# Moving one pair of layer-1 modulation units out of the layer-0 MLP loop and into the layer-1 mixer schedule

A Trainium2 kernel in raw Bass, reviewed for correctness before it was run.

## The reference

~~~python
import math
import jax, jax.numpy as jnp
from jax import lax
import numpy as np
D_MODEL = 1024
BATCH = 1
SEQ = 256
DEPTH = 2
HEAD_DIM = 64
N_HEADS_A = 4
N_HEADS_B = 4
N_HEADS_C = 4
N_HEADS_D = 4
WA = N_HEADS_A * HEAD_DIM
WB = N_HEADS_B * HEAD_DIM
WC = N_HEADS_C * HEAD_DIM
WD = N_HEADS_D * HEAD_DIM
MIX_WIDTH = WA + WB + WC + WD
DIFF_HALF = HEAD_DIM // 2
Q_BLOCK = 128
MOBA_BLOCK = 256
MOBA_TOPK = 3
DSA_Q_RANK = 128
DSA_KV_RANK = 128
IDX_HEADS = 4
IDX_DIM = 64
DSA_TOPK_MAX = 256
T5_BUCKETS = 32
T5_MAX_DIST = 128
N_BIAS_HEADS = N_HEADS_A + N_HEADS_B + N_HEADS_D
D_FF = 2816
CONV_WIDTH = 3
EPS = 1e-6
NEG = -1e30
SPLIT_SIZES = (WA, WA, WA,
               WB, WB, WB,
               WC, WC, WC, N_HEADS_C, WC,
               DSA_Q_RANK, DSA_KV_RANK, IDX_DIM, IDX_HEADS)
IN_COLS = sum(SPLIT_SIZES)
kernel_name = "hybrid_parallel_heads_diff_moba_fox_dsa_convffn"
def _rms_norm(x, gain=None):
    xf = x.astype(jnp.float32)
    y = xf * lax.rsqrt(jnp.mean(xf * xf, axis=-1, keepdims=True) + EPS)
    if gain is not None:
        y = y * gain.astype(jnp.float32)
    return y.astype(x.dtype)
def _t5_bucket(dist):
    max_exact = T5_BUCKETS // 2
    d = jnp.maximum(dist, 0)
    ratio = jnp.maximum(d, 1).astype(jnp.float32) / max_exact
    large = max_exact + (jnp.log(ratio) / math.log(T5_MAX_DIST / max_exact)
                         * (T5_BUCKETS - max_exact)).astype(jnp.int32)
    large = jnp.minimum(large, T5_BUCKETS - 1)
    return jnp.where(d < max_exact, d, large)
def _sweep(block_fn, n_blocks):
    out = lax.map(block_fn, jnp.arange(n_blocks))
    nb, b, qb, h, d = out.shape
    return out.transpose(1, 0, 2, 3, 4).reshape(b, nb * qb, h, d)
def _diff_attention(q, k, v, lam, subln_gain, lambda_init, tab):
    S = v.shape[1]
    scale = DIFF_HALF ** -0.5
    kpos = jnp.arange(S)
    def block(i):
        q0 = i * Q_BLOCK
        qb = lax.dynamic_slice_in_dim(q, q0, Q_BLOCK, axis=1)
        dist = (q0 + jnp.arange(Q_BLOCK))[:, None] - kpos[None, :]
        bias = tab[:, _t5_bucket(dist)]
        logits = jnp.einsum('bqhcd,bkhcd->bchqk', qb, k).astype(jnp.float32) * scale + bias
        logits = jnp.where(dist >= 0, logits, NEG)
        p = jax.nn.softmax(logits, axis=-1)
        attn = p[:, 0] - lam * p[:, 1]
        return jnp.einsum('bhqk,bkhd->bqhd', attn.astype(v.dtype), v)
    o = _sweep(block, S // Q_BLOCK)
    return _rms_norm(o, subln_gain) * (1.0 - lambda_init)
def _moba_attention(q, k, v, tab):
    B, S, H, dh = q.shape
    scale = dh ** -0.5
    nb = -(-S // MOBA_BLOCK)
    kk = min(MOBA_TOPK, nb)
    pad = nb * MOBA_BLOCK - S
    kpad = jnp.pad(k, ((0, 0), (0, pad), (0, 0), (0, 0)))
    vpad = jnp.pad(v, ((0, 0), (0, pad), (0, 0), (0, 0)))
    kbh = kpad.reshape(B, nb, MOBA_BLOCK, H, dh).transpose(0, 3, 1, 2, 4)
    vbh = vpad.reshape(B, nb, MOBA_BLOCK, H, dh).transpose(0, 3, 1, 2, 4)
    kmean = jnp.mean(kbh.astype(jnp.float32), axis=3).astype(k.dtype)
    bi = jnp.arange(B)[:, None, None, None]
    hi = jnp.arange(H)[None, None, :, None]
    hi5 = jnp.arange(H)[None, None, :, None, None]
    blk_ids = jnp.arange(nb)
    in_blk = jnp.arange(MOBA_BLOCK)
    def block(i):
        q0 = i * Q_BLOCK
        qb = lax.dynamic_slice_in_dim(q, q0, Q_BLOCK, axis=1)
        qpos = q0 + jnp.arange(Q_BLOCK)
        cur = q0 // MOBA_BLOCK
        gate = jnp.einsum('bqhd,bhnd->bqhn', qb, kmean).astype(jnp.float32)
        gate = jnp.where(blk_ids < cur, gate, NEG)
        _, sel = lax.top_k(gate, kk)
        sel_valid = sel < cur
        ksel = kbh[bi, hi, sel]
        vsel = vbh[bi, hi, sel]
        s_sel = jnp.einsum('bqhd,bqhnkd->bqhnk', qb, ksel).astype(jnp.float32) * scale
        kpos_sel = sel[..., None] * MOBA_BLOCK + in_blk
        dist_sel = qpos[None, :, None, None, None] - kpos_sel
        s_sel = s_sel + tab[hi5, _t5_bucket(dist_sel)]
        s_sel = jnp.where(sel_valid[..., None], s_sel, NEG)
        k_own = lax.dynamic_slice_in_dim(kpad, cur * MOBA_BLOCK, MOBA_BLOCK, axis=1)
        v_own = lax.dynamic_slice_in_dim(vpad, cur * MOBA_BLOCK, MOBA_BLOCK, axis=1)
        dist_own = qpos[:, None] - (cur * MOBA_BLOCK + in_blk)[None, :]
        s_own = jnp.einsum('bqhd,bkhd->bqhk', qb, k_own).astype(jnp.float32) * scale
        s_own = s_own + tab[:, _t5_bucket(dist_own)].transpose(1, 0, 2)[None]
        s_own = jnp.where(dist_own[None, :, None, :] >= 0, s_own, NEG)
        logits = jnp.concatenate([s_sel.reshape(B, Q_BLOCK, H, kk * MOBA_BLOCK), s_own], axis=-1)
        p = jax.nn.softmax(logits, axis=-1).astype(v.dtype)
        p_sel = p[..., :kk * MOBA_BLOCK].reshape(B, Q_BLOCK, H, kk, MOBA_BLOCK)
        p_own = p[..., kk * MOBA_BLOCK:]
        return (jnp.einsum('bqhnk,bqhnkd->bqhd', p_sel, vsel)
                + jnp.einsum('bqhk,bkhd->bqhd', p_own, v_own))
    return _sweep(block, S // Q_BLOCK)
def _forgetting_attention(q, k, v, f_logit):
    S = q.shape[1]
    scale = HEAD_DIM ** -0.5
    cf = jnp.cumsum(jax.nn.log_sigmoid(f_logit.astype(jnp.float32)), axis=1).transpose(0, 2, 1)
    kpos = jnp.arange(S)
    def block(i):
        q0 = i * Q_BLOCK
        qb = lax.dynamic_slice_in_dim(q, q0, Q_BLOCK, axis=1)
        cq = lax.dynamic_slice_in_dim(cf, q0, Q_BLOCK, axis=2)
        dist = (q0 + jnp.arange(Q_BLOCK))[:, None] - kpos[None, :]
        logits = (jnp.einsum('bqhd,bkhd->bhqk', qb, k).astype(jnp.float32) * scale
                  + cq[..., None] - cf[:, :, None, :])
        logits = jnp.where(dist >= 0, logits, NEG)
        p = jax.nn.softmax(logits, axis=-1)
        return jnp.einsum('bhqk,bkhd->bqhd', p.astype(v.dtype), v)
    return _sweep(block, S // Q_BLOCK)
def _dsa_attention(q, k, v, q_idx, k_idx, w_idx, tab):
    B, S, H, dh = q.shape
    scale = dh ** -0.5
    topk = min(DSA_TOPK_MAX, S // 4)
    kpos = jnp.arange(S)
    def block(i):
        q0 = i * Q_BLOCK
        qpos = q0 + jnp.arange(Q_BLOCK)
        qb = lax.dynamic_slice_in_dim(q, q0, Q_BLOCK, axis=1)
        qi = lax.dynamic_slice_in_dim(q_idx, q0, Q_BLOCK, axis=1)
        wi = lax.dynamic_slice_in_dim(w_idx, q0, Q_BLOCK, axis=1)
        score = jnp.einsum('bqhd,bkd->bqhk', qi, k_idx).astype(jnp.float32) * IDX_DIM ** -0.5
        score = jnp.einsum('bqhk,bqh->bqk', jax.nn.relu(score), wi.astype(jnp.float32))
        score = jnp.where((qpos[:, None] >= kpos[None, :])[None], score, NEG)
        _, sel = lax.top_k(score, topk)
        valid = sel <= qpos[None, :, None]
        ksel = jax.vmap(lambda kb, ib: kb[ib])(k, sel)
        vsel = jax.vmap(lambda vb, ib: vb[ib])(v, sel)
        s = jnp.einsum('bqhd,bqkhd->bqhk', qb, ksel).astype(jnp.float32) * scale
        dist = qpos[None, :, None] - sel
        s = s + tab[:, _t5_bucket(dist)].transpose(1, 2, 0, 3)
        s = jnp.where(valid[:, :, None, :], s, NEG)
        p = jax.nn.softmax(s, axis=-1).astype(v.dtype)
        return jnp.einsum('bqhk,bqkhd->bqhd', p, vsel)
    return _sweep(block, S // Q_BLOCK)
def _causal_depthwise_conv(u, w, b):
    C = u.shape[-1]
    out = lax.conv_general_dilated(u, w[:, None, :].astype(u.dtype), window_strides=(1,),
                                   padding=[(CONV_WIDTH - 1, 0)],
                                   dimension_numbers=('NWC', 'WIO', 'NWC'),
                                   feature_group_count=C)
    return out + b
def _conv_glu_ffn(h, w_up, conv_w, conv_b, w_down):
    u = _causal_depthwise_conv(h @ w_up, conv_w, conv_b)
    gate, val = jnp.split(u, 2, axis=-1)
    return (jax.nn.silu(gate) * val) @ w_down
def setup_inputs(seed: int = 0) -> dict:
    key = jax.random.key(seed)
    ks = jax.random.split(key, 20)
    f32 = jnp.float32
    def nrm(k, shape, scale):
        return jax.random.normal(k, shape, f32) * scale
    return {
        "x": nrm(ks[0], (BATCH, SEQ, D_MODEL), 1.0),
        "c": nrm(ks[1], (BATCH, D_MODEL), 1.0),
        "w_ada": nrm(ks[2], (DEPTH, D_MODEL, 6 * D_MODEL), D_MODEL ** -0.5),
        "b_ada": nrm(ks[3], (DEPTH, 6 * D_MODEL), 0.02),
        "norm1_gain": 1.0 + nrm(ks[4], (DEPTH, D_MODEL), 0.02),
        "w_in": nrm(ks[5], (DEPTH, D_MODEL, IN_COLS), D_MODEL ** -0.5),
        "f_bias": 2.0 + nrm(ks[6], (DEPTH, N_HEADS_C), 0.5),
        "diff_lambda": nrm(ks[7], (DEPTH, 4, DIFF_HALF), 0.1),
        "diff_subln_gain": 1.0 + nrm(ks[8], (DEPTH, HEAD_DIM), 0.02),
        "w_dq_up": nrm(ks[9], (DEPTH, DSA_Q_RANK, WD), DSA_Q_RANK ** -0.5),
        "w_didx_q": nrm(ks[10], (DEPTH, DSA_Q_RANK, IDX_HEADS * IDX_DIM), DSA_Q_RANK ** -0.5),
        "w_dkv_up": nrm(ks[11], (DEPTH, DSA_KV_RANK, 2 * WD), DSA_KV_RANK ** -0.5),
        "w_out": nrm(ks[12], (DEPTH, MIX_WIDTH, D_MODEL), MIX_WIDTH ** -0.5),
        "t5_table": nrm(ks[13], (T5_BUCKETS, N_BIAS_HEADS), 0.5),
        "norm2_gain": 1.0 + nrm(ks[14], (DEPTH, D_MODEL), 0.02),
        "w_ffn_up": nrm(ks[15], (DEPTH, D_MODEL, 2 * D_FF), D_MODEL ** -0.5),
        "ffn_conv_w": nrm(ks[16], (DEPTH, CONV_WIDTH, 2 * D_FF), CONV_WIDTH ** -0.5),
        "ffn_conv_b": nrm(ks[17], (DEPTH, 2 * D_FF), 0.02),
        "w_ffn_down": nrm(ks[18], (DEPTH, D_FF, D_MODEL), D_FF ** -0.5),
        "final_gain": 1.0 + nrm(ks[19], (D_MODEL,), 0.02),
    }
def reference(x, c, w_ada, b_ada, norm1_gain, w_in, f_bias, diff_lambda, diff_subln_gain,
              w_dq_up, w_didx_q, w_dkv_up, w_out, t5_table, norm2_gain, w_ffn_up,
              ffn_conv_w, ffn_conv_b, w_ffn_down, final_gain):
    B, S, _ = x.shape
    split_points = np.cumsum(SPLIT_SIZES)[:-1].tolist()
    tab_a = t5_table[:, :N_HEADS_A].T
    tab_b = t5_table[:, N_HEADS_A:N_HEADS_A + N_HEADS_B].T
    tab_d = t5_table[:, N_HEADS_A + N_HEADS_B:].T
    cond = jax.nn.silu(c)
    def heads(t, n):
        return t.reshape(B, S, n, HEAD_DIM)
    for l in range(DEPTH):
        mod = cond @ w_ada[l] + b_ada[l]
        sh1, sc1, g1, sh2, sc2, g2 = [m[:, None, :] for m in jnp.split(mod, 6, axis=-1)]
        h = _rms_norm(x, norm1_gain[l]) * (1.0 + sc1) + sh1
        proj = h @ w_in[l]
        (qa, ka, va, qb, kb, vb, qc, kc, vc, fc, gc,
         qlat, kvlat, kidx, widx) = jnp.split(proj, split_points, axis=-1)
        lambda_init = 0.8 - 0.6 * math.exp(-0.3 * l)
        lq1, lk1, lq2, lk2 = diff_lambda[l]
        lam = jnp.exp(jnp.sum(lq1 * lk1)) - jnp.exp(jnp.sum(lq2 * lk2)) + lambda_init
        o_a = _diff_attention(qa.reshape(B, S, N_HEADS_A, 2, DIFF_HALF),
                              ka.reshape(B, S, N_HEADS_A, 2, DIFF_HALF),
                              heads(va, N_HEADS_A), lam, diff_subln_gain[l], lambda_init, tab_a)
        o_b = _moba_attention(heads(qb, N_HEADS_B), heads(kb, N_HEADS_B), heads(vb, N_HEADS_B), tab_b)
        o_c = _forgetting_attention(heads(qc, N_HEADS_C), heads(kc, N_HEADS_C), heads(vc, N_HEADS_C),
                                    fc + f_bias[l])
        o_c = o_c.reshape(B, S, WC) * jax.nn.sigmoid(gc)
        q_lat = _rms_norm(qlat)
        kv_lat = _rms_norm(kvlat)
        q_d = heads(q_lat @ w_dq_up[l], N_HEADS_D)
        q_i = (q_lat @ w_didx_q[l]).reshape(B, S, IDX_HEADS, IDX_DIM)
        k_d, v_d = jnp.split(kv_lat @ w_dkv_up[l], 2, axis=-1)
        o_d = _dsa_attention(q_d, heads(k_d, N_HEADS_D), heads(v_d, N_HEADS_D), q_i, kidx,
                             widx * IDX_HEADS ** -0.5, tab_d)
        o = jnp.concatenate([o_a.reshape(B, S, WA), o_b.reshape(B, S, WB), o_c,
                             o_d.reshape(B, S, WD)], axis=-1)
        x = x + g1 * (o @ w_out[l])
        h = _rms_norm(x, norm2_gain[l]) * (1.0 + sc2) + sh2
        x = x + g2 * _conv_glu_ffn(h, w_ffn_up[l], ffn_conv_w[l], ffn_conv_b[l], w_ffn_down[l])
    return _rms_norm(x, final_gain)
_drawn_inputs = setup_inputs
def setup_inputs(seed=0):
    import zlib
    import numpy as np
    out = dict(_drawn_inputs(seed))
    spreads = {}
    factors = {'norm1_gain': 4.199,
     'diff_lambda': 3.941,
     'diff_subln_gain': 7.942,
     'norm2_gain': 2.919,
     'ffn_conv_b': 3.515,
     'final_gain': 2.887}
    for name, (base, spread) in spreads.items():
        noise = np.random.default_rng([zlib.crc32(name.encode()), seed]).standard_normal(out[name].shape)
        drawn = base * np.exp(spread * noise) if base else spread * noise
        out[name] = __import__('jax').numpy.asarray(drawn.astype(out[name].dtype))
    for name, factor in factors.items():
        out[name] = (out[name] * factor).astype(out[name].dtype)
    return out
~~~

## The kernel before

This version passed the check below.

Parts that the change does not touch are left out, as marked.

~~~python
import math
from contextlib import ExitStack
import concourse.bass as bass
import numpy as np
from concourse import mybir
F32 = mybir.dt.float32
F32R = mybir.dt.float32r
ACT = mybir.ActivationFunctionType
ALU = mybir.AluOpType
AX = mybir.AxisListType
P = 128
EPS = 1e-6
BIG = 1e30
TAKEN = -3e38
D_MODEL, SEQ, DEPTH, D_FF = 1024, 256, 2, 2816
HEAD, HALF, HEADS = 64, 32, 4
GROUP = HEADS * HEAD
KT = D_MODEL // P
TT = SEQ // P
UC = 256
FT = D_FF // P
STEPS = FT // 2
BUCKETS, T5_MAX = 32, 128
TOPK = min(256, SEQ // 4)
REPEAT = 32
C_FC = 9 * GROUP
IN_COLS = C_FC + HEADS + GROUP + 2 * P + HEAD + HEADS
TAIL = IN_COLS - C_FC
T_GC, T_LAT = HEADS, HEADS + GROUP
T_KIDX = T_LAT + 2 * P
T_WIDX = T_KIDX + HEAD
IN_UNITS = [("tail", 512, TAIL - 512), ("tail", 256, 256), ("tail", 0, 256)]
NARROW = TAIL - 512
IN_UNITS += [(what, g, UC) for g in range(3) for what in "qkv"]
NI = len(IN_UNITS)
NO = D_MODEL // UC
PER_LAYER = NI + NO + 3 * STEPS
RAW = 3
MAPS = [(0, h, c) for h in range(4) for c in range(2)] + [(g, h, 0) for g in (1, 3, 2) for h in range(4)]
TURNS = [0, 1, 3, 2]
OUT_K = [k for g in TURNS for k in (2 * g, 2 * g + 1)]
NM = len(MAPS)
SCALE = [HALF ** -0.5, HEAD ** -0.5, HEAD ** -0.5, HEAD ** -0.5]
V_BADA, V_N1, V_N2, V_CB = 0, 48, 56, 64
V_W0, V_W1 = 128, 128 + 2 * FT
V_W2, V_FIN = 256, 256 + 2 * FT
VROWS = [64 + 2 * FT, 4 * FT, 2 * FT + KT]
def bucket_rows():
    y = np.arange(384)
    dist = SEQ - 1 - y
    exact = BUCKETS // 2
    d = np.maximum(dist, 0)
    ratio = np.maximum(d, 1).astype(np.float32) / np.float32(exact)
    large = exact + (np.log(ratio) / np.float32(math.log(T5_MAX / exact)) * np.float32(BUCKETS - exact)).astype(np.int32)
    bucket = np.where(d < exact, d, np.minimum(large, BUCKETS - 1))
    rows = np.zeros((BUCKETS + 1, 384), np.float32)
    rows[bucket, y] = dist >= 0
    rows[BUCKETS] = dist < 0
    return rows
NA = 6 * D_MODEL // UC
SETUP_ADA = NA // 3
PAIR_TO = NA - 4
PAIR_FROM = [SETUP_ADA, PAIR_TO]
GAP_PAIRS = {1: [(0, PAIR_TO), (0, PAIR_TO + 2)], 2: [(1, PAIR_TO - 4), (1, PAIR_TO - 2)],
             3: [(1, PAIR_TO), (1, PAIR_TO + 2)]}
GAP_BANKS = {1: (5, 6), 2: (3, 2), 3: (5, 6)}
GAP_BANK = {p: b for n in GAP_PAIRS for p, b in zip(GAP_PAIRS[n], GAP_BANKS[n])}
MLP_STEPS = [tuple(range(1, 9)), ()]
LAG = 2
def mlp_ada(l, j):
    if j not in MLP_STEPS[l]:
        return []
    first = 2 * MLP_STEPS[l].index(j)
    return [("ada", l + 1, u) for u in (first, first + 1)]
def gap_units(n):
    return [("ada", l, u + half) for l, u in GAP_PAIRS.get(n, []) for half in range(2)]
def pair_units(l, u):
    return (u // 2, u // 2 + SETUP_ADA // 2) if l == 0 and u < SETUP_ADA else (u, u + 1)
def direct_units():
    units = [("ada", 0, u) for first in range(0, SETUP_ADA, 2) for u in pair_units(0, first)]
    for l in range(DEPTH):
        for e in layer_schedule(l):
            if e[0] == "latents":
                units.append(("dsa", l, 0))
            elif e[0] == "pair":
                units += [("ada", e[1], e[2]), ("ada", e[1], e[2] + 1)]
        units += gap_units(2 * l + 1)
        for j in range(STEPS):
            units += mlp_ada(l, j)
        units += gap_units(2 * l + 2)
    return units
def layer_schedule(l):
    s = []
    pairs = [("pair", l, u) for u in range(PAIR_FROM[l], PAIR_TO, 2)]
    late = list(pairs)
    gap = GAP_PAIRS.get(2 * l, [])
    choose = [("choose", r) for r in range(TOPK // 8)]
    scored, turned = [], []
    at = [0]
    def values(ms):
        for m in ms:
            s.append(("values", m))
            if m % 4 == 3:
                s.append(("heads", m // 4))
            if m == 7:
                s.append(("subln", 0))
            if m == 9:
                s.append(("subln_end", 0))
    def maps(n):
        nonlocal scored, turned
        s.extend(("probs", m) for m in scored)
        values(turned)
        turned = scored
        scored = list(range(at[0], min(at[0] + n, NM)))
        at[0] += len(scored)
        if scored:
            s.append(("scores", scored[0]))
        for m in scored:
            s.append(("softmax", m))
    def split(i):
        s.extend([("split_hi", i), ("split_lo", i)])
    def choice():
        s.append(choose.pop(0))
    def pair():
        if late:
            s.append(late[0])
    def pair_turn():
        if late:
            s.append(("pair_turn",) + late.pop(0)[1:])
    if l == 0:
        s += [("unit", 0, 6, KT), ("evac", 0), ("split_hi", 3), ("unit", 1, 6, KT), ("evac", 1), ("unit", 2, 6, KT),
              ("evac", 2), ("narrow", 0), ("split_lo", 3), ("latents_norm", 0), ("split_hi", 4), ("split_lo", 4),
              ("forget", 0), ("unit", 3, 0, KT), ("evac", 3), ("latents", 0), ("split_hi", 5), ("split_lo", 5)]
    else:
        for k in range(KT):
            s += [("unit", 0, k, k + 1), ("unit", 1, k, k + 1)]
        s += [("evac", 0), ("evac", 1), ("narrow", 0)]
        s += [("split_hi", 3), ("latents_norm", 0), ("split_lo", 3), ("unit", 2, 0, 4)]
        s += [("pair_turn",) + p for p in gap[0:1]]
        s += [("unit", 2, 4, KT), ("evac", 2), ("latents", 0)]
        s += [("pair_turn",) + p for p in gap[1:2]]
        s += [("split_hi", 4), ("split_lo", 4)]
        s += [("split_hi", 5), ("split_lo", 5), ("forget", 0)]
        s += [("unit", 3, 0, KT), ("evac", 3), ("latents_up", 0)]
    def first_half(i):
        s.append(("unit", i, 0, KT // 2))
    def second_half(i):
        s.extend([("unit", i, KT // 2, KT), ("evac", i)])
    if l:
        split(6)
    first_half(4)
    if l == 0:
        s.append(("latents_up", 0))
        split(6)
    second_half(4)
    s += [("index", 0), ("index", 1), ("forget_up", 0), ("index", 2), ("index", 3)]
    split(7)
    first_half(5)
    maps(2)
    second_half(5)
    s.append(("split_hi", 8))
    maps(2)
    s.append(("split_lo", 8))
    choice()
    first_half(6)
    pair()
    choice()
    second_half(6)
    pair_turn()
    s.append(("split_hi", 9))
    maps(2)
    s.append(("split_lo", 9))
    choice()
    first_half(7)
    if l == 0:
        pair()
    maps(2)
    choice()
    second_half(7)
    if l == 0:
        pair_turn()
    s.append(("split_hi", 10))
    maps(2)
    s.append(("split_lo", 10))
    choice()
    first_half(8)
    pair()
    choice()
    second_half(8)
    pair_turn()
    s.append(("split_hi", 11))
    maps(2)
    s.append(("split_lo", 11))
    choice()
    choice()
    first_half(9)
    pair()
    second_half(9)
    pair_turn()
    s.append(("split_hi", NI))
    maps(2)
    s.append(("split_lo", NI))
    first_half(10)
    if l == 0:
        pair()
    maps(2)
    second_half(10)
    if l == 0:
        pair_turn()
    s.append(("split_hi", NI + 1))
    maps(2)
    s.append(("split_lo", NI + 1))
    first_half(11)
    maps(2)
    s.append(("turn", 0))
    second_half(11)
    s.append(("split_hi", NI + 2))
    s += [("probs", m) for m in scored]
    s += [("unit", NI, 0, 2), ("turn", 1), ("split_lo", NI + 2)]
    values(turned)
    s += [("unit", NI + 1, 0, 2), ("turn", 2)]
    values(scored)
    pair()
    s += [("unit", NI, 2, 4), ("unit", NI + 1, 2, 4)]
    pair_turn()
    s += [("unit", NI, 4, 6), ("turn", 3), ("unit", NI + 1, 4, 6), ("unit", NI + 2, 0, 3)]
    assert not late and not choose and at[0] == NM
    for i, k0 in ((NI, 6), (NI + 1, 6), (NI + 2, 3), (NI + 3, 0)):
        s.append(("unit", i, k0, KT))
        if i + RAW < NI + NO + 2:
            s.append(("split_hi", i + RAW))
        s.append(("resid", i - NI))
        if i + RAW < NI + NO + 2:
            s.append(("split_lo", i + RAW))
    s.append(("mean", NO - 1))
    return s
def trunk(nc, x, c, w_ada, b_ada, norm1_gain, w_in, f_bias, diff_lambda, diff_subln_gain, w_dq_up,
          w_didx_q, w_dkv_up, w_out, t5_table, norm2_gain, w_ffn_up, ffn_conv_w, ffn_conv_b,
          w_ffn_down, final_gain, buckets, out):
    DIRECT = direct_units()
    DSLOTS = 4
    direct_at = {u: a for a, u in enumerate(DIRECT)}
    schedules = [layer_schedule(l) for l in range(DEPTH)]
    lam_init = [0.8 - 0.6 * math.exp(-0.3 * l) for l in range(DEPTH)]
    with ExitStack() as ctx:
        def sb(name, shape, dt=F32):
            return ctx.enter_context(nc.sbuf_tensor(name, shape, dt))
        def sem(name):
            return ctx.enter_context(nc.semaphore(name))
        bank = [ctx.enter_context(nc.psum_tensor(f"bank{i}", [P, 512], F32)) for i in range(8)]
        raw = [sb(f"raw{i}", [P, KT * UC]) for i in range(RAW)]
        w_hi = [sb(f"w_hi{i}", [P, KT * UC], F32R) for i in range(RAW)]
        w_lo = [sb(f"w_lo{i}", [P, KT * UC], F32R) for i in range(RAW)]
        direct = [sb(f"direct{i}", [P, KT * UC]) for i in range(DSLOTS)]
        xT = sb("xT", [P, KT, SEQ])
        act_hi = sb("act_hi", [P, KT, SEQ], F32R)
        act_lo = sb("act_lo", [P, KT, SEQ], F32R)
        mlp_hi = sb("mlp_hi", [P, 2, SEQ], F32R)
        mlp_lo = sb("mlp_lo", [P, 2, SEQ], F32R)
        qkT = sb("qkT", [P, 4, 2, 2, SEQ])
        qiT = sb("qiT", [P, 2, SEQ])
        kiT = sb("kiT", [P, SEQ])
        v_sb = sb("v_sb", [P, 4, TT, GROUP])
        tail = sb("tail", [P, TT, TAIL])
        bias = sb("bias", [P, 3 * HEADS, SEQ])
        own_bias = sb("own_bias", [P, HEADS, 3, P])
        chosen_bias = sb("chosen_bias", [P, HEADS, 3, P])
        work = sb("work", [P, 6 * 384])
# ... lines 269 to 300 left out
        toeplitz = nc.dram_tensor("toeplitz", (3 * HEADS, REPEAT, 384), F32, kind="Internal").ap()
# ... lines 302 to 432 left out
        def pair_bank(l, u):
            if l == 0 and u < SETUP_ADA:
                return bank[(6, 5)[u // 2 % 2]]
            return bank[GAP_BANK.get((l, u), 7)]
# ... lines 437 to 455 left out
        pair_no, sum_no = {}, {}
        for u in range(0, SETUP_ADA, 2):
            pair_no[(0, u)] = len(pair_no)
        for l in range(DEPTH):
            for e in schedules[l]:
                if e[0] == "pair":
                    pair_no[e[1:]] = len(pair_no)
            for p in GAP_PAIRS.get(2 * l + 1, []):
                pair_no[p] = len(pair_no)
            for j in range(STEPS):
                for e in mlp_ada(l, j):
                    sum_no[e[1:]] = len(sum_no)
            for p in GAP_PAIRS.get(2 * l + 2, []):
                pair_no[p] = len(pair_no)
        scaled_no = {k: n for n, k in enumerate(k for k in sum_no if k[1] % 2)}
# ... lines 471 to 475 left out
        SC = HEADS + NM
# ... lines 477 to 482 left out
        NT = len(turn_order)
# ... lines 484 to 711 left out
        def _(pe):
# ... lines 713 to 729 left out
            def ada(l, u):
                free = max(u - 2, 0) if l == 0 and u < SETUP_ADA else ada_no(l, u)
                for half in range(2):
                    ada_half(l, u, half, free)
# ... lines 734 to 738 left out
            def ada_columns(l, u, n):
# ... lines 740 to 745 left out
                turned[0] = ada_no(l, u + n)
            turned = [SETUP_ADA]
            def mean_part(n, tiles):
                for k in tiles:
# ... lines 750 to 773 left out
            def mean_square(n):
                (first, second) = GAP_PAIRS[n]
                free = ada_no(*first)
                mean_early(n)
# ... lines 778 to 890 left out
            for l in range(DEPTH):
# ... lines 892 to 1037 left out
                up_first()
                pairs = GAP_PAIRS[norm + 1]
                ada_turn(*pairs[0])
                for j in range(1, STEPS):
# ... lines 1042 to 1060 left out
        def _(act):
# ... lines 1062 to 1118 left out
            for l in range(DEPTH):
# ... lines 1120 to 1123 left out
                for e in schedules[l]:
# ... lines 1125 to 1127 left out
                    elif st == "narrow":
                        act.wait_ge(narrow_turned, l + 1)
                        nc.scalar.activation(tail[:, :, TAIL - NARROW:TAIL], bank[6][:, 0:TT * NARROW].rearrange(
                            "p (t n) -> p t n", t=TT), ACT.Copy).then_inc(narrow_read, 1)
                    elif st == "pair" or (st == "pair_turn" and tuple(e[1:]) in GAP_BANK):
                        take_rows(e[1], e[2])
                    elif st == "evac":
# ... lines 1135 to 1221 left out
                modulated(2 * l + 1, l, 3 * KT)
                take_rows(*GAP_PAIRS[2 * l + 1][0])
                def last_tap(j, which):
                    o = which if j == 0 else 3 * j - 1 + which
# ... lines 1226 to 1233 left out
                for j in range(STEPS):
# ... lines 1235 to 1237 left out
                    if j == 0:
                        take_rows(*GAP_PAIRS[2 * l + 1][1])
                    split_hi(first + (3 * j + 3 if j < STEPS - 1 else 3 * STEPS - 1))
                    last_tap(j, 1)
# ... lines 1242 to 1262 left out
        def _(dve):
# ... lines 1264 to 1351 left out
            for l in range(DEPTH):
# ... lines 1353 to 1357 left out
                for e in schedules[l]:
# ... lines 1359 to 1487 left out
                    elif st == "resid":
                        if i == 0:
                            wait_mod(NA * l + PAIR_TO)
                            amplitudes(l, 1)
                        if i == NO - 1:
# ... lines 1493 to 1516 left out
                for j in range(STEPS):
# ... lines 1518 to 1520 left out
                    if j < 2:
                        take_mod(*GAP_PAIRS[2 * l + 1][j])
                    for e in mlp_ada(l, j - LAG - 1)[:1]:
                        take_columns(e[1], e[2], 2)
# ... lines 1525 to 1534 left out
                for e in mlp_ada(l, STEPS - 1 - LAG)[:1]:
                    take_columns(e[1], e[2], 2)
                wait_mod(NA * (l + 1) + (SETUP_ADA if l + 1 < DEPTH else 0))
                if l + 1 < DEPTH:
                    split_lo(unit_no(l + 1, 0), unit_width(0))
# ... lines 1540 to 1557 left out
def kernel(**inputs):
# ... lines 1559 to 1566 left out
    args = [nc.dram_tensor(n, a.shape, mybir.dt.from_np(a.dtype), kind="ExternalInput").ap() for n, a in arrays.items()]
    args.append(nc.dram_tensor("out_0", (1, SEQ, D_MODEL), F32, kind="ExternalOutput").ap())
# ... lines 1569 to 1572 left out
~~~

## The change

The adaLN modulation of layer 1 takes 24 weight units, computed ahead of need in three places: as column sums inside the layer-0 MLP steps, as row pairs in the gaps around the norms, and as row pairs inside the mixer schedule. The edit takes one step of two units off the MLP loop. It shifts the second gap's two pairs down by one, and lets layer 1's mixer schedule carry pair (1, 18) in bank 7, as layer 0 already does for its own pairs. This lightens the tail of the layer-0 MLP and uses slack in the layer-1 attention phase.

~~~diff
--- before.py
+++ after.py
@@ -59,14 +59,14 @@
     return rows
 NA = 6 * D_MODEL // UC
 SETUP_ADA = NA // 3
 PAIR_TO = NA - 4
-PAIR_FROM = [SETUP_ADA, PAIR_TO]
-GAP_PAIRS = {1: [(0, PAIR_TO), (0, PAIR_TO + 2)], 2: [(1, PAIR_TO - 4), (1, PAIR_TO - 2)],
+PAIR_FROM = [SETUP_ADA, PAIR_TO - 2]
+GAP_PAIRS = {1: [(0, PAIR_TO), (0, PAIR_TO + 2)], 2: [(1, PAIR_TO - 6), (1, PAIR_TO - 4)],
              3: [(1, PAIR_TO), (1, PAIR_TO + 2)]}
 GAP_BANKS = {1: (5, 6), 2: (3, 2), 3: (5, 6)}
 GAP_BANK = {p: b for n in GAP_PAIRS for p, b in zip(GAP_PAIRS[n], GAP_BANKS[n])}
-MLP_STEPS = [tuple(range(1, 9)), ()]
+MLP_STEPS = [tuple(range(1, 8)), ()]
 LAG = 2
 def mlp_ada(l, j):
     if j not in MLP_STEPS[l]:
         return []
~~~

## The check

The check is the build for the chip, then a run in the instruction-level simulator with its race detector on. The run must end, and the outputs must be finite and agree with the reference within bounds. The ways it can end:

A. it passes
B. a data race: two accesses to the same memory (SBUF, PSUM or DRAM) that nothing orders, a PSUM bank conflict among them
C. a semaphore race: a wait that different increments can meet, or an increment or clear that is not ordered with a wait and can change what the wait sees
D. deadlock or hang: instructions wait on each other for ever, whether the build finds the cycle, the simulator stops, or the run times out
E. NaN or inf turns up in an output or on the way
F. wrong values: finite, but they differ from the reference by more than the check allows
G. a read of memory that was never written or still holds another tile's data, or an access out of bounds
H. the build refuses the kernel: no space, an operand or instruction that the hardware rules do not allow, or a check of the builder such as low-precision accumulation
I. the chip stops the program with an error

## The review, before the run

**Coverage of units.** `NA` = 24, `SETUP_ADA` = 8, `PAIR_TO` = 20.
- Before, layer 1 had MLP units 0–15 (8 steps × 2), gap 2 on 16–19 and gap 3 on 20–23.
- After, it has MLP 0–13 (`range(1, 8)`, 7 steps), gap 2 on 14–17, the mixer pair 18–19 and gap 3 on 20–23.
- Every unit appears once and in ascending order, so cumulative waits such as `wait_mod(NA * l + PAIR_TO)` keep their meaning.

**Schedule generator.** For `l == 1`, `late` is `[("pair", 1, 18)]`. The first unconditional `pair()` follows `first_half(6)`, and `pair_turn()` pops it after `second_half(6)`. Later calls find `late` empty, so `assert not late` holds. Layer 0 keeps six pairs.

**Need dates.**
- The end of layer 0 waits for `NA + SETUP_ADA` = 32 units; the MLP supplies 24 + 14 = 38.
- Layer 1's `resid` 0 waits for 44; the `pair_turn` of (1, 18) comes long before it.
- Units 14–19 feed shift 2 and scale 2, which nothing uses before that point.

**Step lag.** DVE takes step `j - LAG - 1`, so steps 1–7 are taken at j = 4–10, all inside `for j in range(STEPS)`. The trailing `mlp_ada(l, STEPS - 1 - LAG)` asks for step 8 and now yields nothing. No columns are left untaken.

**Pair numbering.**
- Layer 0 ends at 11 (gap 1), gap 2 is 12 and 13, (1, 18) is 14, and gap 3 is 15 and 16.
- The dictionary is built in the order gap 2, layer-1 schedule, gap 3, which is also the schedule's order.
- Gap 3 changes parity. That matters only if a row buffer is hard-wired to a gap, and nothing visible does so.

**Direct slots.**
- The list keeps 50 entries: MLP 25–38, gap 2 39–42, dsa 43, pair 44–45, gap 3 46–49.
- With `DSLOTS = 4`, 44 and 45 reuse the slots of gap-2 units 40 and 41, consumed before layer 1. Units 48 and 49 wait for the pair itself.
- Layer 0 has the same dependence (21–24 on the late pairs 17–20), so a load order driven by `DIRECT` does not close a cycle.
- The DMA issue code is not shown, so this rests on its being driven by the list.

**Bank 7.**
- `GAP_BANK.get((l, u), 7)` sends (1, 18) to bank 7. Layer 0 runs pair (0, 8) there at the same schedule point.
- `ada` sets `free = ada_no(1, 18)`, which is 42 if units are numbered as `NA * l + u`. That is reached when DVE has taken (1, 16), whose turn stands near the start of the layer-1 schedule.
- ACT takes the rows at `st == "pair"`, and only there since (1, 18) has left `GAP_BANK`; gap 2's pairs still go through the `pair_turn` branch. No pair is taken twice or missed.

**Least trusted place: gap 2 in banks 3 and 2.**
- `mean_square` uses `free = ada_no(*first)`, which falls from 40 to 38 for n = 2. The old value was reached by DVE's `take_columns` after the MLP loop; the new one by its take at j = 10.
- That wait also happened to order PE behind all of DVE's step-10 work. If the reads of banks 2 and 3 had no other guard, PE could now overwrite them early.
- If these are up-projection banks, the last down projection already needs the finished gated product, hence the end of those reads.
- If they are down accumulators, the mean needs the updated residual, though this helps only if the mean's wait precedes the ada halves. Gaps 1 and 3 already run with a `free` met well before their gap, so `mean_square` cannot lean on `free` alone there.
- The PE order inside `mean_square` is not visible, so this is closed by inference.

**Semaphore kinds.** PE, ACT and DVE walk the same events in the same order. No visible wait gains a second incrementing engine.

**Space and dtype.** No tile, shape or dtype changes.

**Numerics.** Units 14 and 15 move from the column-sum path to the row-pair path already used for other units. They affect only layer 1's second modulation, after the last top-k choice.

Chances: A 83%, B 6%, C 2%, D 5%, E 0.5%, F 2%, G 1%, H 0.4%, I 0.1%.

Forecast: A

## The result

The version passed the check. It also gave the right result on a Trainium2 chip.

## An earlier try

An earlier version of this change deadlocked:

~~~text
DeadlockException: Deadlock detected!
simulate(): machine quiescent with 18 timeline(s) still parked — deadlock:
  core 0 I-262: parked on SemWait { wait: SyncWait { sync_type: semaphore, id: 132, ant_name: Some("direct_used"), wait_mode: sem_ge_imm, wait_value: Some(26), wait_reg: None }, receive_overhead_ns: 0 }
  core 0 I-3900: parked on SemWait { wait: SyncWait { sync_type: semaphore, id: 137, ant_name: Some("mod_ready"), wait_mode: sem_ge_imm, wait_value: Some(40), wait_reg: None }, receive_overhead_ns: 12 }
  core 0 I-560: parked on SemWait { wait: SyncWait { sync_type: semaphore, id: 146, ant_name: Some("ms_inv"), wait_mode: sem_ge_imm, wait_value: Some(3), wait_reg: None }, receive_overhead_ns: 35 }
  core 0 I-562: parked on DeviceAcquire { device: Engine { engine: Pool, component: WAIT_STAGE }, role: OTHER, parts: DeviceParts { mask: 65535, mode: 0 } }
  core 0 I-564: parked on DeviceAcquire { device: Engine { engine: Pool, component: WAIT_STAGE }, role: OTHER, parts: DeviceParts { mask: 65535, mode: 0 } }
  core 0 I-568: parked on DeviceAcquire { device: Engine { engine: Pool, component: WAIT_STAGE }, role: OTHER, parts: DeviceParts { mask: 65535, mode: 0 } }
[cut]
~~~

From that version to this one:

~~~diff
--- before.py
+++ after.py
@@ -54,21 +54,20 @@
     large = exact + (np.log(ratio) / np.float32(math.log(T5_MAX / exact)) * np.float32(BUCKETS - exact)).astype(np.int32)
     bucket = np.where(d < exact, d, np.minimum(large, BUCKETS - 1))
     rows = np.zeros((BUCKETS + 1, 384), np.float32)
     rows[bucket, y] = dist >= 0
     rows[BUCKETS] = dist < 0
     return rows
 NA = 6 * D_MODEL // UC
 SETUP_ADA = NA // 3
 PAIR_TO = NA - 4
-PAIR_FROM = [SETUP_ADA, PAIR_TO - 6]
-PAIR_UPTO = [PAIR_TO, PAIR_TO - 4]
-GAP_PAIRS = {1: [(0, PAIR_TO), (0, PAIR_TO + 2)], 2: [(1, PAIR_TO - 4), (1, PAIR_TO - 2)],
+PAIR_FROM = [SETUP_ADA, PAIR_TO - 2]
+GAP_PAIRS = {1: [(0, PAIR_TO), (0, PAIR_TO + 2)], 2: [(1, PAIR_TO - 6), (1, PAIR_TO - 4)],
              3: [(1, PAIR_TO), (1, PAIR_TO + 2)]}
 GAP_BANKS = {1: (5, 6), 2: (3, 2), 3: (5, 6)}
 GAP_BANK = {p: b for n in GAP_PAIRS for p, b in zip(GAP_PAIRS[n], GAP_BANKS[n])}
 MLP_STEPS = [tuple(range(1, 8)), ()]
 LAG = 2
 def mlp_ada(l, j):
     if j not in MLP_STEPS[l]:
         return []
     first = 2 * MLP_STEPS[l].index(j)
@@ -86,19 +85,19 @@
             elif e[0] == "pair":
                 units += [("ada", e[1], e[2]), ("ada", e[1], e[2] + 1)]
         units += gap_units(2 * l + 1)
         for j in range(STEPS):
             units += mlp_ada(l, j)
         units += gap_units(2 * l + 2)
     return units
 def layer_schedule(l):
     s = []
-    pairs = [("pair", l, u) for u in range(PAIR_FROM[l], PAIR_UPTO[l], 2)]
+    pairs = [("pair", l, u) for u in range(PAIR_FROM[l], PAIR_TO, 2)]
     late = list(pairs)
     gap = GAP_PAIRS.get(2 * l, [])
     choose = [("choose", r) for r in range(TOPK // 8)]
     scored, turned = [], []
     at = [0]
     def values(ms):
         for m in ms:
             s.append(("values", m))
             if m % 4 == 3:
~~~

## Which parts matter

Each of these was run through the same check:

- the change without its part at lines 63 to 64 (from `PAIR_FROM = [SETUP_ADA, PAIR_TO]`) of the kernel before: deadlocked ("DeadlockException: Deadlock detected! / simulate(): machine quiescent with 18 timeline(s) still parked — deadlock: /   core 0 I-262: parked on SemWait { wait: SyncWait { sync_type: semaphore, id: 132, ant_name: Some("direct_used"), wait_mode: sem_ge_imm, wait_value: Some(26), wait_reg: None }, receive_overhead_ns: 0 }")
- the change without its part at lines 68 to 68 (from `MLP_STEPS = [tuple(range(1, 9)), ()]`) of the kernel before: failed with a data race ("RaceCondition: Single-core race (core 0) / WRITE(direct1) without proper synchronization with prior op READ(direct1) which is Pool instruction #89, but this WRITE is only synchronized with Pool instructions through #87. The current op is SDMA packets on HWDGE queue of SP (qSPDynamicHW) engines 0,1,2,3,4,5,6,7,8,9,10,11,12,13,14,15 (#111 on engine 0). / Prior Instruction I-561 :  PL TensorTensor wait:S[pool_scaled]>=8 out=[dt.float32@direct1_set:[[2048, 128], [1, 1024]]] in=[dt.float32@direct1_set:[[2048, 128], [1, 1024]], dt.float32@direct1_set+1024:[[20")

## Why

The change holds because three tables still tile layer 1's 24 units in the order in which they run. With `PAIR_TO` = 20, `tuple(range(1, 8))` gives the layer-0 MLP seven steps, units 0–13. Gap 2 takes 14–17, the mixer pair is (1, 18), and gap 3 takes 20–23. Waits on the running count of finished units depend on that order as well as on the total.

**Gap 2, deadlock.** `mean_square` computes `free = ada_no(*first)`. If units are numbered as `NA * l + u`, this is 24 + 14 = 38. Finished before it are layer 0's 24 units and 14 MLP units, also 38. The last two are taken at j = 10, the last trip, by `mlp_ada(l, j - LAG - 1)`, which is then step 7. The trailing call asks for step 8 and returns nothing.

The earlier try had the same MLP steps and also covered every unit once, but out of order. Gap 2 held 16–19 and the mixer held (1, 14). In code order the waiter is gap 2, after the layer-0 MLP loop, needing 40 units. The holder is the take of (1, 14), inside the layer-1 schedule after `first_half(6)`, hence after gap 2. With 38 finished, 40 cannot come. The tool shows I-3900 parked on `mod_ready` at 40, which fits; its engine and line are not printed.

The run without the part at lines 63 to 64 also deadlocks. There MLP stops at 13 and gap 2 starts at 16, so units 14 and 15 are never made and 40 is again out of reach. Its printed wait is `direct_used` at 26, as in the earlier try. Counting only the entries of `DIRECT` outside the MLP, 8 + 1 + 12 + 4 = 25 come before gap 2. A value of 26 would therefore be gap 2's first release. The increments are left out, so this is a fit.

**Direct slots, race.** The table `direct_at = {u: a for a, u in enumerate(DIRECT)}` holds one index per unit, so it needs each unit once. The run without the `MLP_STEPS` part lists (1, 14) and (1, 15) twice, in MLP step 8 and in gap 2. The dictionary keeps the later index: (1, 14) moves from 39 to 41 and (1, 15) from 40 to 42. The run fails with an SP DMA write of `direct1` against a Pool read that waits for `pool_scaled` at 8. If `pool_scaled` counts one per MLP step, that read belongs to the last of the eight steps. If a slot is the index modulo `DSLOTS`, 41 gives slot 1, while 39, 40 and 42 give 3, 0 and 2. The Pool would then be reading the slot of the later entry of (1, 14). The slot formula is not printed.

In the final version no key repeats, and the list has 50 entries as before. Under that formula entries 44 and 45 reuse the slots of entries 40 and 41, which are gap 2's.

**Bank 7.** `GAP_BANK.get((l, u), 7)` gives bank 7 to (1, 18), since it is no longer a gap pair. ACT then takes its rows at `st == "pair"`, once. The run reported no race there.

**Banks 3 and 2.** Gap 2's `free` falls from 40 to 38, so this wait can be met earlier. The race detector found nothing, so the accesses are ordered in that run. Which line orders them cannot be seen.

Speed was not shown by any run.

## On a chip

The version gave the right result on a Trainium2 chip, as the result states; how many runs that was is not shown. The PSUM page of the Trainium skill says that two engines on one bank and quadrant are not arbitrated and that colliding reads mostly return wrong data, so the reuse of banks 2, 3 and 7 rests on semaphores, which the simulator's race detector judged.

## The review in hindsight

The forecast was right. The deciding step was "Every unit appears once and in ascending order, so cumulative waits such as `wait_mod(NA * l + PAIR_TO)` keep their meaning." Both halves proved necessary: the earlier try kept "once" but lost the order and deadlocked, the run without the part at lines 63 to 64 kept the order but left two units out and deadlocked, and the run without the `MLP_STEPS` part listed two units twice and raced.

The review also found the tight value, 38, and the trip that meets it, j = 10. For gap 2 it used that value to ask whether PE might run too early in banks 3 and 2. It did not state that 38 finished units against a wait of 38 leaves no margin, which is the condition the earlier try broke by two. The doubt about banks 3 and 2 did not come true, and the review marked its closing as inference, which was fair because the order inside `mean_square` is left out.

The direct-slot argument was sound but did not use `direct_at`, the printed line that makes a repeated unit dangerous.

## What to carry to other kernels

When precomputed work is moved between phases and waits use a running count computed from item numbers, as `ada_no(*first)` is here, check that each item appears once and also that item numbers rise in execution order; the earlier try met the first condition, broke the second and deadlocked. For each phase, compare the count its first item waits for with the count the phases before it can supply. Where a dictionary maps items to slots, look for keys listed twice, since the later index silently replaces the earlier one; the run that listed two units twice failed with a race on a slot.
